# A change to a kernel

A Trainium2 kernel in Tile for eight cores. Each change is traced through the code before it is run; then its result is given, and at the end why.

## The inputs

From the reference program:

~~~python
D_MODEL = 2048
BATCH = 1
SEQ = 256
DEPTH = 2
HEAD_DIM = 128
Q_BLOCK = 128
NORM_EPS = 1e-6
FOX_HEADS = 8
FOX_W = FOX_HEADS * HEAD_DIM
DIFF_HEADS = 4
DIFF_V_DIM = 2 * HEAD_DIM
DIFF_QK_W = DIFF_HEADS * 2 * HEAD_DIM
DIFF_V_W = DIFF_HEADS * DIFF_V_DIM
MLA_HEADS = 8
MLA_Q_RANK = 512
MLA_KV_RANK = 512
MLA_NOPE = 128
MLA_ROPE = 64
MLA_V = 128
ROPE_THETA = 10000.0
MOBA_HEADS = 8
MOBA_W = MOBA_HEADS * HEAD_DIM
MOBA_BLOCK = 256
MOBA_TOPK = 3
MOBA_Q_CHUNK = 16
MEM_LEN = 256
XATTN_HEADS = 4
XATTN_DIM = 128
XATTN_W = XATTN_HEADS * XATTN_DIM
FFN_DIM = 4 * D_MODEL
AB_IN = 3 * FOX_W + FOX_HEADS + 2 * DIFF_QK_W + DIFF_V_W
AB_OUT = FOX_W + DIFF_V_W
CD_IN = MLA_Q_RANK + MLA_KV_RANK + MLA_ROPE + 3 * MOBA_W
CD_OUT = MLA_HEADS * MLA_V + MOBA_W
N_EVEN = (DEPTH + 1) // 2
N_ODD = DEPTH // 2
kernel_name = 'hybrid_fox_diff_mla_moba_trunk'
_drawn_inputs = setup_float32
def setup_float32(seed: int = 0) -> dict:
    key = jax.random.key(0)
    ks = jax.random.split(key, 20)
    nrm = lambda k, shp, sc: jax.random.normal(k, shp, jnp.float32) * sc
    gain = lambda k, shp: 1.0 + 0.02 * jax.random.normal(k, shp, jnp.float32)
    return {
        'x': nrm(ks[0], (BATCH, SEQ, D_MODEL), 1.0),
        'mem': nrm(ks[1], (BATCH, MEM_LEN, D_MODEL), 1.0),
        'mem_norm': gain(ks[2], (D_MODEL,)),
        'mem_wkv': nrm(ks[3], (D_MODEL, 2 * XATTN_W), D_MODEL ** -0.5),
        'norms': gain(ks[4], (DEPTH, 6, D_MODEL)),
        'xattn_wq': nrm(ks[5], (DEPTH, D_MODEL, XATTN_W), D_MODEL ** -0.5),
        'xattn_wo': nrm(ks[6], (DEPTH, XATTN_W, D_MODEL), XATTN_W ** -0.5),
        'ffn_w1': nrm(ks[7], (DEPTH, D_MODEL, FFN_DIM), D_MODEL ** -0.5),
        'ffn_w2': nrm(ks[8], (DEPTH, FFN_DIM, D_MODEL), FFN_DIM ** -0.5),
        'ab_w_in': nrm(ks[9], (N_EVEN, D_MODEL, AB_IN), D_MODEL ** -0.5),
        'ab_w_out': nrm(ks[10], (N_EVEN, AB_OUT, D_MODEL), AB_OUT ** -0.5),
        'fox_b_f': 2.0 + 0.1 * jax.random.normal(ks[11], (N_EVEN, FOX_HEADS), jnp.float32),
        'diff_lambda': nrm(ks[12], (N_EVEN, 4, HEAD_DIM), 0.1),
        'diff_subln': gain(ks[13], (N_EVEN, DIFF_V_DIM)),
        'cd_w_in': nrm(ks[14], (N_ODD, D_MODEL, CD_IN), D_MODEL ** -0.5),
        'cd_w_out': nrm(ks[15], (N_ODD, CD_OUT, D_MODEL), CD_OUT ** -0.5),
        'mla_q_norm': gain(ks[16], (N_ODD, MLA_Q_RANK)),
        'mla_kv_norm': gain(ks[17], (N_ODD, MLA_KV_RANK)),
        'mla_w_uq': nrm(ks[18], (N_ODD, MLA_Q_RANK, MLA_HEADS * (MLA_NOPE + MLA_ROPE)), MLA_Q_RANK ** -0.5),
        'mla_w_ukv': nrm(ks[19], (N_ODD, MLA_KV_RANK, MLA_HEADS * (MLA_NOPE + MLA_V)), MLA_KV_RANK ** -0.5),
    }
def setup_float32(seed=0):
    import zlib
    import numpy as np
    out = dict(_drawn_inputs(seed))
    spreads = {}
    factors = {'fox_b_f': 27.16, 'diff_subln': 4.027, 'mla_q_norm': 8.0, 'mla_kv_norm': 8.0}
    for name, (base, spread) in spreads.items():
        noise = np.random.default_rng([zlib.crc32(name.encode()), seed]).standard_normal(out[name].shape)
        drawn = base * np.exp(spread * noise) if base else spread * noise
        out[name] = __import__('jax').numpy.asarray(drawn.astype(out[name].dtype))
    for name, factor in factors.items():
        out[name] = (out[name] * factor).astype(out[name].dtype)
    return out
def setup_inputs():
    return {k: jnp.asarray(v).astype(jnp.bfloat16) for k, v in setup_float32(0).items()}
~~~

## The kernel

This version passes the check below. Parts that the changes do not touch are left out, as marked.

~~~python
import collections
import contextlib
import math
import ml_dtypes
import numpy as np
import concourse.bass as bass
from concourse import mybir
BF = mybir.dt.bfloat16
FH = mybir.dt.float16
F32 = mybir.dt.float32
ALU = mybir.AluOpType
AF = mybir.ActivationFunctionType
AX = mybir.AxisListType.X
EIGHT = ("core_a", "core_b", "hbm")
GROUPS = [list(range(8))]
NEG = -1e30
LAM_INIT = 0.8 - 0.6 * math.exp(0.0)
SCALE = 128.0 ** -0.5
MLA_SCALE = 192.0 ** -0.5
EPS = 1e-6
CT = 128
NCH = 256 // CT
TS = CT // 8
def input_shard_spec():
    return {
        "mem_wkv": (None, EIGHT),
        "ffn_w1": (None, None, EIGHT),
        "ffn_w2": (None, EIGHT, None),
        "ab_w_out": (None, EIGHT, None),
    }
def _tables():
# ... lines 32 to 34 left out
    def alibi(slope):
        return np.where(keep, -slope * np.abs(rel), NEG)
    bias = np.zeros((8, 128, 768), np.float32)
# ... lines 38 to 53 left out
    fold = np.tile(np.eye(64, dtype=np.float32), (2, 2))
# ... lines 55 to 62 left out
def kernel(tc, ins, outs):
    nc = tc.nc
    V, S, G, T, D = nc.vector, nc.scalar, nc.gpsimd, nc.tensor, nc.sync
# ... lines 66 to 71 left out
    pid = D.partition_id()
    with contextlib.ExitStack() as es:
        cp = es.enter_context(tc.sbuf_pool(name="const", bufs=1))
        wp = es.enter_context(tc.sbuf_pool(name="wts", bufs=1))
        ap = es.enter_context(tc.sbuf_pool(name="act", bufs=1))
        kp = es.enter_context(tc.sbuf_pool(name="work", bufs=1))
        pp = es.enter_context(tc.psum_pool(name="psum", bufs=1))
        def mmps(c, shape, dtype=F32):
            return pp.tile(shape, dtype, name="mm", tag=f"mm{c}", bufs=2)
        def chps(c, shape, dtype=F32):
            return pp.tile(shape, dtype, name="ch", tag=f"ch{c}", bufs=2)
        def first_last(i, n):
            return dict(start=i == 0, stop=i == n - 1)
        clk = {"pe": 0.0, "act": 0.0, "dve": 0.0, "dma": 0.0}
        GAP = {"pe": 0.0, "act": 0.06, "dve": 0.06, "dma": 0.0}
        recent = collections.deque()
        class Thread:
            t, e, bulk, stage, wait, side = 0.0, "dve", False, 0, None, False
        cur = [None]
        def spend(e, cost):
            th = cur[0]
            if th is None:
                return
            end = max(clk[e], th.t + (GAP[e] if th.e == e else 0.17)) + cost
            clk[e] = end
            if not th.side:
                th.t, th.e = end, e
        class Engine:
            def __init__(self, real, e):
                self.real, self.e = real, e
            def __getattr__(self, name):
                fn = getattr(self.real, name)
                def call(out, *args, **kw):
                    ops = [out] + [x for x in args if isinstance(x, bass.AP)]
                    n = max(math.prod(x.shape[1:]) for x in ops)
                    if self.e == "act":
                        spend("act", max(0.11, 0.05 + n * 0.00083))
                    else:
                        half = all(x.dtype != F32 for x in ops)
                        spend("dve", 0.065 + n * (0.0005 if half else 0.00105))
                    return fn(out, *args, **kw)
                return call
        V, S = Engine(nc.vector, "dve"), Engine(nc.scalar, "act")
        @contextlib.contextmanager
        def aside():
            cur[0].side = True
            yield
            cur[0].side = False
        def mm(o, lhsT, rhs, **flags):
            n = math.prod(o.shape[1:]) * (4 if rhs.dtype == F32 else 1)
            while recent and recent[0][0] < clk["pe"] - 3.4:
                recent.popleft()
            warm = sum(x[1] for x in recent) > 3060
            spend("pe", max(0.027, n / (1950.0 if warm else 1200.0)))
            recent.append((clk["pe"], n))
            T.matmul(o, lhsT, rhs, **flags)
        def tr(o, x, eye):
            spend("pe", 0.055)
            T.transpose(o, x, eye)
        def at(t):
            cur[0].t = max(cur[0].t, t)
        done = {}
        def finished(key):
            done[key] = cur[0].t
        def until(key):
            if key not in done:
                cur[0].wait = key
                yield
            at(done[key])
        threads = []
        def spawn(g, t=0.0, bulk=False, stage=0):
            th = Thread()
            th.g, th.t, th.bulk, th.stage = g, t, bulk, stage
            threads.append(th)
        def interleave():
            while threads:
                free = [th for th in threads if th.wait is None or th.wait in done]
                now = [th for th in free if th.t <= clk["pe"] + (0 if th.bulk else 0.25)]
                th = min(now, key=lambda x: (x.bulk, x.stage)) if now else min(free, key=lambda x: x.t)
                th.wait = None
                cur[0] = th
                try:
                    next(th.g)
                except StopIteration:
                    threads.remove(th)
                cur[0] = None
        chain = []
        depth = [4]
        def wload(dst, src):
            one = D.dma_start(out=dst, in_=src)
            if len(chain) >= depth[0]:
                tc.add_manual_dep(
                    one.ins, chain[-depth[0]].name,
                    mybir.DependencyInfo(mybir.DependencyClass.Sync, mybir.DependencyReason.DATA), reason="pace",
                )
            chain.append(one.ins)
            nbytes = 2 * math.prod(dst.shape)
            clk["dma"] = max(clk["dma"], clk["pe"]) + nbytes / 330e3 * (2 if dst.shape[-1] < 256 else 1)
        epsb = cp.tile([128, 1], F32, name="epsb")
        V.memset(epsb[:], EPS)
        zero = cp.tile([128, 1], F32, name="zero")
        V.memset(zero[:], 0.0)
        nc.scalar.preload_act_table_set("natural_log_exp_and_others")
        cb = cp.tile([128, 256], BF, name="cb")
        D.dma_start(out=cb[:], in_=d_cb[:, :])
        ident, fold = cb[:, 0:128], cb[:, 128:256]
        def rows(name, src, tag):
            t = wp.tile([NCH * TS, 2048], BF, name=name, tag=tag)
            v = src.rearrange("(c q) d -> c q d", c=NCH)
            for c in range(NCH):
                D.dma_start(out=t[c * TS:(c + 1) * TS, :], in_=v[c, bass.ds(pid * TS, TS), :])
            return t
        xr = rows("xr", ins["x"][0], "wx2")
        gr = [kp.tile([128, 128], BF, name=f"gr{i}") for i in range(2)]
        nrows = ins["norms"].rearrange("l n (j p) -> (l n j) p", p=128)
        V.memset(gr[1][:], 0.0)
        D.dma_start(out=gr[0][:], in_=nrows[0:128, :])
        consts = cp.tile([128, 4, 128], BF, name="consts")
# ... lines 190 to 192 left out
        onesf = cp.tile([128, 1], F32, name="onesf")
        V.memset(onesf[:], 1.0)
        identh = cp.tile([128, 128], FH, name="identh")
        V.tensor_copy(identh[:], ident)
        wab = ins["ab_w_in"][0].rearrange("(j p) n -> p j n", p=128)
        off = pid * 256 + (pid // 4) * 2056
        wqk = wp.tile([128, 16, 2, 256], BF, name="wqk0", tag="wa")
        wv = wp.tile([128, 16, 264], BF, name="wv0", tag="wb")
        wload(wv[:, :, 256:264], wab[:, :, 3072:3080])
        cf = cp.tile([128, 384], F32, name="cf")
        tri, rope = cf[:, 0:128], cf[:, 128:384]
        tb = cp.tile([128, 3, 256], BF, name="tb")
        sc = cp.tile([128, 32], F32, name="sc")
        bfb = cp.tile([128, 8], BF, name="bfb")
        for g in range(4):
            k = slice(4 * g, 4 * g + 4)
            wload(wqk[:, k, 0, :], wab[:, k, bass.ds(off, 256)])
            wload(wqk[:, k, 1, :], wab[:, k, bass.ds(off + 1024, 256)])
            wload(wv[:, k, 0:256], wab[:, k, bass.ds(off + 2048, 256)])
            if g == 1:
                D.dma_start(out=bfb[:], in_=ins["fox_b_f"][0:1, :].to_broadcast([128, 8]))
                D.dma_start(out=sc[:], in_=d_scal[bass.ds(pid * 128, 128), :])
                D.dma_start(out=cf[:, 0:128], in_=d_cf[:, 0:128])
        D.dma_start(out=tb[:].rearrange("p a k -> p (a k)"), in_=d_bias[bass.ds(pid * 128, 128), :])
        memr = rows("memr", ins["mem"][0], "wy1")
        D.dma_start(out=gr[1][0:64, :], in_=nrows[128:192, :])
        D.dma_start(out=gr[1][64:80, :], in_=ins["mem_norm"].rearrange("(j p) -> j p", p=128))
        D.dma_start(out=gr[1][80:84, :], in_=ins["mla_q_norm"].rearrange("a (j p) -> (a j) p", p=128))
        D.dma_start(out=gr[1][84:88, :], in_=ins["mla_kv_norm"].rearrange("a (j p) -> (a j) p", p=128))
        D.dma_start(out=gr[1][88:90, :], in_=ins["diff_subln"].rearrange("a (j p) -> (a j) p", p=128))
        lamt = kp.tile([128, 512], BF, name="lamt", tag="sb0")
        D.dma_start(out=lamt[:], in_=ins["diff_lambda"].rearrange("a f d -> a (f d)").to_broadcast([128, 512]))
        D.dma_start(out=cf[:, 128:384], in_=d_cf[:, 128:384])
        wo0 = wp.tile([128, 2, 2048], BF, name="wo0", tag="wout")
        wmk = wp.tile([128, 16, 128], BF, name="wmk")
        for g in range(4):
            k = slice(4 * g, 4 * g + 4)
            wload(wmk[:, k], ins["mem_wkv"].rearrange("(j p) n -> p j n", p=128)[:, k])
        def load_wo(t, rows_):
            for j in range(2):
                for n in (slice(0, 1024), slice(1024, 2048)):
                    wload(t[:, j, n], rows_(j)[:, n])
        load_wo(wo0, lambda j: ins["ab_w_out"][0, j * 128:(j + 1) * 128, :])
        wxq, wxo, w1, w2 = [], [[], []], [], []
        def load_xq(l):
            if l == 0:
                big = wp.tile([128, 12, 512], BF, name="wxqa", tag="wx1")
                rest = wp.tile([128, 4, 512], BF, name="wxqb", tag="wx2")
                wxq.append([big[:, k] for k in range(12)] + [rest[:, k] for k in range(4)])
                parts = [big[:, 2 * g:2 * g + 2] for g in range(6)] + [rest[:, 2 * g:2 * g + 2] for g in range(2)]
            else:
                t = wp.tile([128, 16, 512], BF, name="wxq1", tag="wa")
                wxq.append([t[:, k] for k in range(16)])
                parts = [t[:, 2 * g:2 * g + 2] for g in range(8)]
            src = ins["xattn_wq"][l].rearrange("(j p) n -> p j n", p=128)
            for g in range(8):
                wload(parts[g], src[:, 2 * g:2 * g + 2, :])
        def load_xo(l, rows_):
            for j in rows_:
                wxo[l].append(j)
                r = len(wxo[l]) - 1
                for n in (slice(0, 1024), slice(1024, 2048)):
                    wload(j[:, n], ins["xattn_wo"][l, r * 128:(r + 1) * 128, n])
        def load_w1(l):
            t = wp.tile([128, 16, 1024], BF, name=f"w1_{l}", tag="w1")
            src = ins["ffn_w1"][l].rearrange("(j p) n -> p j n", p=128)
            for g in range(16):
                wload(t[:, g, :], src[:, g, :])
            w1.append(t)
        def load_w2(l):
            if l == 0:
                parts = [wp.tile([128, 4, 2048], BF, name="w2a0", tag="wa")]
            else:
                parts = [wp.tile([128, 3, 2048], BF, name="w2a1", tag="wx1"),
                         wp.tile([128, 1, 2048], BF, name="w2d1", tag="wy1")]
            parts += [wp.tile([128, 2, 2048], BF, name=f"w2{t}{l}", tag=f"w{t}") for t in "bc"]
            rows_ = [t[:, k] for t in parts for k in range(t.shape[1])]
            for g in range(16):
                n = slice((g % 2) * 1024, (g % 2 + 1) * 1024)
                wload(rows_[g // 2][:, n], ins["ffn_w2"][l, (g // 2) * 128:(g // 2 + 1) * 128, n])
            w2.append(rows_)
        gt = cp.tile([128, 218], BF, name="gt")
        def gains(i):
            p0 = chps(0, [128, 128], BF)
            tr(p0[:], gr[i][:], ident)
            n = 128 if i == 0 else 90
            V.tensor_copy(gt[:, 128 * i:128 * i + n], p0[:, 0:n])
        def gcol(i):
            return gt[:, 16 * i:16 * i + 16].unsqueeze(2).to_broadcast([128, 16, TS])
        def rsq(dst, src, n, power=-0.5, bias=epsb):
            tmp = kp.tile([128, n], F32, name="lnt", tag=f"lnt{n}", bufs=2)
            S.activation(tmp[:], src, AF.Ln, bias=bias[:])
            S.activation(dst, tmp[:], AF.Exp, scale=power)
        def small(name, c, dtype=F32, bufs=1):
            return kp.tile([128, 16, TS], dtype, name=name, tag=f"{name}{c}", bufs=bufs)
        def meansq(c, src, beside=None):
            sq = small("sq", c, BF)
            S.activation(sq[:], src, AF.Square)
            if beside is not None:
                with aside():
                    beside()
            yield
            st = chps(c, [128, TS])
            for j in range(16):
                mm(st[:], c2048, sq[:, j, :], **first_last(j, 16))
            return st
        def rinv(c, src, extra=None, beside=None):
            st = yield from meansq(c, src, beside)
            if extra is not None:
                t = kp.tile([128, TS], F32, name="msx", tag=f"msx{c}")
                V.tensor_tensor(t[:], st[:], extra[:], ALU.add)
                st = t
            r = kp.tile([128, TS], F32, name="r", tag=f"r{c}", bufs=2)
            rsq(r[:], st[:], TS, bias=epsb if extra is None else zero)
            return r[:].unsqueeze(1).to_broadcast([128, 16, TS])
        H = [None] * NCH
        E4 = [None] * NCH
        def gained(c, gi):
            hg = small("hgh", c, FH)
            V.tensor_tensor(hg[:], H[c][:], gcol(gi), ALU.mult)
            return hg
        def norm(c, src, gi):
            hg = small("hg", c)
            r = yield from rinv(c, src, None, lambda: V.tensor_tensor(hg[:], src, gcol(gi), ALU.mult))
            u = small("u", c, FH, bufs=2)
            V.tensor_tensor(u[:], hg[:], r, ALU.mult)
            return u
        def eps_unscaled(c):
            st = yield from meansq(c, H[c][:])
            ms = kp.tile([128, TS], F32, name="ms", tag=f"ms{c}")
            V.tensor_scalar(ms[:], st[:], EPS, None, ALU.add)
            e4 = kp.tile([128, TS], F32, name="e4", tag=f"e4{c}")
            V.scalar_tensor_tensor(e4[:], ms[:], EPS, ms[:], ALU.mult, ALU.mult)
            return e4
        def update(c, y, gi, extra=None):
            yg = small("yg", c)
            r = yield from rinv(c, y, extra, lambda: V.tensor_tensor(yg[:], y, gcol(gi), ALU.mult))
            yield
            V.tensor_tensor(yg[:], yg[:], r, ALU.mult)
            h = small("h", c, bufs=2)
            V.tensor_tensor(h[:], H[c][:], yg[:], ALU.add)
            H[c] = h
        UA = ap.tile([128, NCH, 8, 16 * TS], FH, name="UA")
        RA = ap.tile([128, NCH, 8, 16 * TS], FH, name="RA")
        LA = ap.tile([128, NCH, 8, CT], FH, name="LA")
        MB = ap.tile([128, 8, 256], FH, name="MB")
        MU_ = [LA[:].rearrange("p c r f -> p (c r f)").rearrange("p (r f) -> p r f", r=8), MB[:]]
        memK = ap.tile([128, 8, 256], FH, name="memK")
        opened = []
        sent = [0]
        def exchange(c, dst, src, **pat):
            cc = opened[0]
            sem = cc.sems[sent[0]]
            sent[0] += 1
            inc = cc.remote_dma_broadcast_einops(dst, src, remote_sem=sem, **pat)
            cc.wait_inc(sem, inc, acquire=[dst])
            th = cur[0]
            cost = 2 * math.prod(dst.shape) / 360e3
            busy = clk["dma"] > th.t
            clk["dma"] = max(clk["dma"], th.t) + cost
            th.t, th.e = th.t + 0.7 + (1.3 if busy else 0) + cost + 0.3, "dma"
        def send_u(c, u, t=None):
            t = UA[:, c] if t is None else t
            exchange(c, t, u[:].rearrange("p j t -> p (j t)"), repeat="R p f -> S p R f")
            return t.rearrange("p r (j t) -> p j r t", t=TS)
        def contiguous(c, U):
            t = kp.tile([128, 16, CT], FH, name="Uc", tag=f"yp{c}")
            for g in range(4):
                k = slice(4 * g, 4 * g + 4)
                with aside():
                    V.tensor_copy(t[:, k, :].rearrange("p j (r t) -> p j r t", t=TS), U[:, k])
            return t
        def project_out(c, w, X, nk, dtype=FH):
            yp = kp.tile([128, 8, 16, TS], dtype, name="yp", tag=f"yp{c}")
            for g in range(4):
                y = mmps(c, [128, 4, CT])
                for j in range(4):
                    for k in range(nk):
                        mm(y[:, j, :], w[k][:, (4 * g + j) * 128:(4 * g + j + 1) * 128], X[:, k, :],
                                 **first_last(j * nk + k, 4 * nk))
                    if nk == 8 or j == 3:
                        yield
                dst, src = yp[:, :, 4 * g:4 * g + 4, :], y[:].rearrange("p j (s t) -> p s j t", t=TS)
                with aside():
                    if g % 2:
                        V.tensor_copy(dst, src)
                    else:
                        S.activation(dst, src, AF.Copy)
            at(clk["dve"])
            R = RA[:, c] if dtype == FH else RA[:, c].bitcast(dtype)
            exchange(c, R, yp[:].rearrange("p s j t -> p s (j t)"), rearrange="R P S F -> S P R F")
            return R
        def total(c, R):
            eye = identh[:] if R.dtype == FH else ident
            y = chps(c, [128, 16, TS])
            for s in range(8):
                mm(y[:].rearrange("p j t -> p (j t)"), eye, R[:, s, :], **first_last(s, 8))
            return y[:]
        def own(t, name, **kw):
            ps = chps(1, [128, 16, NCH * TS])
            for j in range(16):
                mm(ps[:, j, :], t[:, j * 128:(j + 1) * 128], ident[0:NCH * TS, 0:NCH * TS], **first_last(j, 16))
            parts = [small(name, c, **kw) for c in range(NCH)]
            for c, p in enumerate(parts):
                V.tensor_copy(p[:], ps[:, :, c * TS:(c + 1) * TS])
            return parts
        def softmax_pt(c, sb, np_, nk, kb, heads, coefs, fine=True):
            nm = kp.tile([128, heads], F32, name="nm", tag=f"nm{c}")
# ... lines 401 to 403 left out
            P = kp.tile([128, heads, nk], FH, name="P", tag=f"P{c}")
            sm = kp.tile([128, heads], F32, name="sm", tag=f"sm{c}")
# ... lines 406 to 410 left out
            rs = kp.tile([128, heads], F32, name="rs", tag=f"rs{c}")
            V.reciprocal(rs[:np_], sm[:np_])
            dg = kp.tile([128, 4, 128], FH, name="dg", tag=f"dg{c}")
            if coefs is not None:
                cc = kp.tile([128, 2, 2], F32, name="cc", tag=f"cc{c}")
# ... lines 416 to 435 left out
            PT = kp.tile([128, nt, len(terms), np_], FH, name="PT", tag=f"PT{c}")
# ... lines 437 to 439 left out
        memV = ap.tile([128, 2, 4, 128], FH, name="memV")
        qz = [ap.tile([128, 640], FH, name=f"qz{c}") for c in range(NCH)]
        for t in qz:
            G.memset(t[:], 0.0)
        def xattn(c, l):
            u = gained(c, 6 * l + 2)
            r = yield from rinv(c, H[c][:])
            qp = chps(c, [128, 4, TS])
            for i in range(4):
                for k in range(16):
                    mm(qp[:, i, :], wxq[l][k][:, i * 128:(i + 1) * 128], u[:, k, :], **first_last(16 * i + k, 64))
            V.scalar_tensor_tensor(qz[c][:].rearrange("p (i x) -> p i x", i=4)[:, :, 0:TS], qp[:], SCALE,
                                   r[:, 0:4], ALU.mult, ALU.mult)
            yield
            sp = mmps(c, [128, 256])
            for i in range(4):
                mm(sp[:], qz[c][:, i * 128:(i + 1) * 128], memK[:, i, :], **first_last(i, 4))
            PT = yield from softmax_pt(c, sp[:].unsqueeze(1), 128, 256, 128, 1, None)
            o = chps(c, [128, 4, TS])
            n = 0
            for i in range(4):
                for t in range(2):
                    mm(o[:, i, :], memV[:, t, i, :], PT[:, t, 0, 32 * i:32 * i + TS], **first_last(n, 8))
                    n += 1
            ox = kp.tile([128, 4, TS], FH, name="ox", tag=f"ox{c}")
            V.tensor_copy(ox[:], o[:])
            yield
            y = chps(c, [128, 16, TS])
            for j in range(16):
                for i in range(4):
                    mm(y[:, j, :], wxo[l][i][:, j * 128:(j + 1) * 128], ox[:, i, :], **first_last(4 * j + i, 64))
            return y[:]
        def middle(c, l, R):
            yield from update(c, total(c, R), 6 * l + 1)
            y = yield from xattn(c, l)
            yield from update(c, y, 6 * l + 3)
            U = send_u(c, gained(c, 6 * l + 4))
            arrival = cur[0].t
            cur[0].t = clk["dve"]
            E4[c] = yield from eps_unscaled(c)
            at(arrival)
            return U
        def ffn(c, l, U):
            hd = kp.tile([128, 8, CT], BF, name="hd", tag=f"hd{c}")
            for g in range(2):
                hp = mmps(c, [128, 4, CT])
                for m in range(4):
                    for k in range(16):
                        if k == 8:
                            yield
                        mm(hp[:, m, :], w1[l][:, k, (4 * g + m) * 128:(4 * g + m + 1) * 128], U[:, k],
                                 **first_last(16 * m + k, 64))
                    yield
                rl = kp.tile([128, 4, CT], FH, name="rl", tag="rl", bufs=2)
                now = cur[0].t
                S.activation(rl[:], hp[:], AF.Relu)
                V.tensor_tensor(hd[:, 4 * g:4 * g + 4, :], rl[:], rl[:], ALU.mult)
                if g == 0:
                    cur[0].t = now
            yield
            if l:
                yield from until("w2_1")
            return (yield from project_out(c, w2[l], hd, 8, BF))
        QK = ap.tile([128, 4, 256], FH, name="QK")
        VT = ap.tile([CT, NCH, 256], FH, name="VT")
        CUM = ap.tile([CT, 2, 256], F32, name="CUM")
        gsub = cp.tile([128, 2], F32, name="gsub")
        coef = cp.tile([128, 2, 2], F32, name="coef")
        def setup_scalars():
            V.tensor_scalar(gsub[:], gt[:, 216:218], sc[:, 2:3], sc[:, 1:2], ALU.mult, ALU.add)
            lt = kp.tile([128, 2, 128], F32, name="lt", tag="sb1")
            lam4 = lamt[:].rearrange("p (a b d) -> p a b d", a=2, b=2)
            V.tensor_tensor(lt[:], lam4[:, :, 0, :], lam4[:, :, 1, :], ALU.mult)
            ls = cp.tile([128, 2], F32, name="ls")
            V.reduce_sum(ls[:], lt[:], axis=AX)
            le = cp.tile([128, 2], F32, name="le")
            S.activation(le[:], ls[:], AF.Exp)
            lam = cp.tile([128, 1], F32, name="lam")
            V.scalar_tensor_tensor(lam[:], le[:, 0:1], LAM_INIT, le[:, 1:2], ALU.add, ALU.subtract)
            V.scalar_tensor_tensor(
                coef[:].rearrange("p a b -> p (a b)"), sc[:, 8:12], lam[:], sc[:, 4:8], ALU.mult, ALU.add
            )
        def gates(c, Uc):
            cs = slice(c * CT, (c + 1) * CT)
            fg = chps(c, [CT, 8])
            for k in range(16):
                mm(fg[:], Uc[:, k, :], wv[:, k, 256:264], **first_last(k, 16))
            z = kp.tile([CT, 8], F32, name="z", tag="z", bufs=2)
            V.tensor_tensor(z[:], fg[:], bfb[:CT], ALU.add)
            az = kp.tile([CT, 8], F32, name="az", tag="az")
            V.scalar_tensor_tensor(az[:], z[:], -1.0, z[:], ALU.mult, ALU.max)
            ez = kp.tile([CT, 8], F32, name="ez", tag="ez")
            S.activation(ez[:], az[:], AF.Exp, scale=-1.0)
            lz = kp.tile([CT, 8], F32, name="lz", tag="lz")
            S.activation(lz[:], ez[:], AF.Ln, bias=onesf[:CT])
            lf = kp.tile([CT, 8], F32, name="lf", tag="lf")
            V.scalar_tensor_tensor(lf[:], z[:], 0.0, lz[:], ALU.min, ALU.subtract)
            ll = kp.tile([CT, 2, 8], F32, name="ll", tag="ll")
            V.tensor_tensor(ll[:], sc[:CT, 12:28].rearrange("p (a b) -> p a b", a=2),
                            lf[:].unsqueeze(1).to_broadcast([CT, 2, 8]), ALU.mult)
            l2 = kp.tile([CT, 2], F32, name="l2", tag="l2")
            V.reduce_sum(l2[:], ll[:], axis=AX)
            LB = kp.tile([CT, 2, CT], F32, name="LB", tag=f"LB{c}")
# ... lines 543 to 552 left out
        def biases(c):
            nk = CT * (c + 1)
            bias = kp.tile([CT, 2, nk], F32, name="bias", tag=f"bias{c}")
            V.tensor_tensor(bias[:], CUM[:, :, 0:nk], tb[:CT, 0:1, 256 - nk:].to_broadcast([CT, 2, nk]), ALU.add)
            return bias
        ARRIVE = (9.6, 10.5, 13.0, 16.5)
# ... lines 559 to 575 left out
        def scores(c, parts, scales, bias):
# ... lines 577 to 581 left out
            sb = kp.tile([CT, 2, nk], F32, name="sb", tag=f"sb{c}")
# ... lines 583 to 588 left out
        def values(c, PT, v):
            o = chps(c, [128, 2, CT])
            seq = [(j, t) for j in range(2) for t in range(c + 1)]
            for n, (j, t) in enumerate(seq):
                mm(o[:, j, :], v(t, j), PT[:CT, t, j, :], **first_last(n, len(seq)))
            return o
        def attn0(c, bias):
# ... lines 596 to 598 left out
            PT = yield from softmax_pt(c, sb[:], CT, nk, CT, 2, coef[:], False)
            o = values(c, PT, lambda t, j: VT[:, t, j * 128:(j + 1) * 128])
            sq = kp.tile([128, 2, CT], BF, name="osq", tag=f"bias{c}")
            S.activation(sq[:], o[:], AF.Square)
            osb = kp.tile([128, 2, CT], F32, name="osb", tag=f"sb{c}")
# ... lines 604 to 608 left out
            for j in range(2):
                mm(st[:], c256, sq[:, j, :], **first_last(j, 2))
            ro = kp.tile([128, CT], F32, name="ro", tag="ro")
            rsq(ro[:], st[:], CT, sc[:, 0:1])
            og = kp.tile([128, 2, CT], FH, name="og", tag=f"og{c}")
            V.tensor_tensor(og[:], osb[:], ro[:].unsqueeze(1).to_broadcast([128, 2, CT]), ALU.mult)
            yield
            return og
        L1 = {}
        def load_up():
            wuq = MB[:, 0:4, :].bitcast(BF)
            wuk = MB[:, 4:8, :].bitcast(BF)
            suq = ins["mla_w_uq"][0].rearrange("(j p) n -> p j n", p=128)
            wload(wuq[:, :, 0:192], suq[:, :, bass.ds(pid * 192, 192)])
            wload(wuq[:, :, 192:224], suq[:, :, bass.ds(pid * 192 + 160, 32)])
            wload(wuq[:, :, 224:256], suq[:, :, bass.ds(pid * 192 + 128, 32)])
            wload(wuk, ins["mla_w_ukv"][0].rearrange("(j p) n -> p j n", p=128)[:, :, bass.ds(pid * 256, 256)])
            L1.update(wuq=wuq, wuk=wuk)
        def load_mixer1():
            wcd = ins["cd_w_in"][0].rearrange("(j p) n -> p j n", p=128)
            wl = wp.tile([128, 16, 256], BF, name="wl", tag="wy1")
            wm = wp.tile([128, 16, 3, 128], BF, name="wm", tag="wx1")
            quarters = [slice(4 * g, 4 * g + 4) for g in range(4)]
            for k in quarters:
                wload(wl[:, k, 0:128], wcd[:, k, bass.ds(pid * 128, 128)])
            wload(wl[:, :, 128:192], wcd[:, :, 1024:1088])
            wload(wl[:, :, 192:224], wcd[:, :, 1056:1088])
            wload(wl[:, :, 224:256], wcd[:, :, 1024:1056])
            for k in quarters:
                for i in range(3):
                    wload(wm[:, k, i, :], wcd[:, k, bass.ds(pid * 128 + 1088 + 1024 * i, 128)])
            wo1 = wp.tile([128, 2, 2048], BF, name="wo1", tag="wout")
            load_wo(wo1, lambda j: ins["cd_w_out"][0][bass.ds(pid * 128 + 1024 * j, 128), :])
            L1.update(wl=wl, wm=wm, wo1=wo1)
        MQK = ap.tile([128, 2, 256], FH, name="MQK")
        KR = ap.tile([128, 256], FH, name="KR")
        KN = ap.tile([128, 256], FH, name="KN")
        QN = ap.tile([128, 2, 256], FH, name="QN")
        V1 = ap.tile([CT, NCH, 2, 128], FH, name="V1")
        gtf = cp.tile([128, 8], F32, name="gtf")
        wug = []
        def fold_gains():
            V.tensor_copy(gtf[:], gt[:, 208:216])
            t = wp.tile([128, 2, 4, 256], FH, name="wug", tag="wmk")
            wug.extend((t[:, 0], t[:, 1]))
            for i, w in enumerate((L1["wuq"], L1["wuk"])):
                for j in range(4):
                    V.tensor_scalar(wug[i][:, j, :], w[:, j, :], gtf[:, 4 * i + j:4 * i + j + 1], None, ALU.mult)
        def latents(c, U):
            lp = mmps(c, [128, CT])
            for k in range(16):
                if k % 4 == 0 and k:
                    yield
                mm(lp[:], L1["wl"][:, k, 0:128], U[:, k], **first_last(k, 16))
            lg = kp.tile([128, CT], FH, name="lg", tag=f"lg{c}")
            S.activation(lg[:], lp[:], AF.Copy)
            exchange(c, LA[:, c], lg[:], repeat="R p f -> S p R f")
            return LA[:, c]
        def moba_in(c, U):
            cs = slice(c * CT, (c + 1) * CT)
            Uc = contiguous(c, U)
            at(clk["dve"] - 0.6)
            ps = mmps(c, [128, 4, CT])
            for k in range(16):
                if k % 2 == 0:
                    yield
                for m in range(3):
                    w = L1["wl"][:, k, 128:256] if m == 0 else L1["wm"][:, k, m - 1, :]
                    mm(ps[:, m, :], w, U[:, k], **first_last(4 * k + m, 64))
                mm(ps[:, 3, :], Uc[:, k, :], L1["wm"][:, k, 2, :], **first_last(4 * k + 3, 64))
            kb = kp.tile([128, CT], FH, name="kb", tag=f"kb{c}")
            V.tensor_tensor(kb[:], ps[:, 0, :], rope[:, cs], ALU.mult)
            V.tensor_copy(MQK[:, :, cs], ps[:, 1:3, :])
            with aside():
                S.activation(V1[:, c, 1, :], ps[:, 3, :], AF.Copy)
# ... lines 684 to 689 left out
        def mla_up(c, LAT):
            cs = slice(c * CT, (c + 1) * CT)
            sq = kp.tile([128, 8, CT], BF, name="lsq", tag=f"bias{c}")
# ... lines 693 to 699 left out
            ln = kp.tile([128, 2, CT], F32, name="lln", tag=f"sb{c}")
            S.activation(ln[:], sp[:], AF.Ln, bias=epsb[:])
            rr = kp.tile([128, 2, CT], F32, name="lrr", tag=f"lrr{c}")
# ... lines 703 to 716 left out
            col = kp.tile([CT, 1], F32, name="lcol", tag=f"lcol{c}")
# ... lines 718 to 720 left out
            rt = kp.tile([128, CT], F32, name="rt", tag="rt")
# ... lines 722 to 726 left out
        def attn1(c):
            nk = CT * (c + 1)
            cs = slice(c * CT, (c + 1) * CT)
            sb = scores(c, [
                [(QN[:, 0, cs], KN[:, 0:nk]), (QN[:, 1, cs], KR[:, 0:nk])],
                [(MQK[:, 0, cs], MQK[:, 1, 0:nk])],
            ], (MLA_SCALE, SCALE), tb[:CT, 1:3, 256 - nk:])
            PT = yield from softmax_pt(c, sb[:], CT, nk, CT, 2, None)
            o = values(c, PT, lambda t, j: V1[:, t, j, :])
            og = kp.tile([128, 2, CT], FH, name="og", tag=f"og{c}")
            V.tensor_copy(og[:], o[:])
            yield
            return og
        chunks = range(NCH)
        load_xq(0)
        xo0 = [wp.tile([128, 2, 2048], BF, name=f"wxo{i}", tag=f"wy{i + 1}") for i in range(2)]
# ... lines 743 to 745 left out
        def memory():
            at(21.0)
            yield
            gains(1)
            MU = []
            mh = own(memr, "mh")
            for c in chunks:
                MU.append((yield from norm(c, mh[c][:], 12)))
            MU = [send_u(c, MU[c], MU_[c]) for c in chunks]
            arrival = cur[0].t
            with aside():
                setup_scalars()
            finished("scalars")
            at(arrival)
            yield
            mk = kp.tile([128, 256], FH, name="mk")
            kps = chps(1, [128, 256])
            n = 0
            for c in range(NCH):
                for k in range(16):
                    mm(kps[:, c * CT:(c + 1) * CT], wmk[:, k, :], MU[c][:, k], **first_last(n, 16 * NCH))
                    n += 1
            V.tensor_copy(mk[:], kps[:])
            exchange(0, memK[:], mk[:], repeat="R p f -> S p R f")
            yield
            for t in range(2):
                vp = chps(t, [128, 4, 128], FH)
                for i in range(4):
                    tr(vp[:, i, :], memK[:, 4 + i, t * 128:(t + 1) * 128], identh[:])
                V.tensor_copy(memV[:, t], vp[:])
                yield
            finished("mem")
        Ucs = {}
        def forget():
            at(11.5)
            yield
            for c in chunks:
                yield from until(f"Uc{c}")
                yield from gates(c, Ucs[c])
                finished(f"gate{c}")
        def loads():
            def after(key):
                for c in chunks:
                    yield from until(f"{key}{c}")
            yield from until("mem")
            load_up()
            yield from after("mid0_")
            depth[0] = 3
            load_mixer1()
            t = wp.tile([128, 2048], BF, name="wxo2", tag="wx2")
            q = wp.tile([128, 2, 2048], BF, name="wxo3", tag="wy2")
            load_xo(1, [t[:], q[:, 0], q[:, 1]])
            yield from until("ffn0_0")
            fold_gains()
            load_xo(1, [MB[:].rearrange("p k f -> p (k f)").bitcast(BF)])
            finished("mixer1")
            yield from until("ffn0_1")
            load_xq(1)
            load_w1(1)
            finished("x1")
            yield from after("moba")
            load_w2(1)
            finished("w2_1")
        def warm():
            at(2.4)
            cur[0].bulk, cur[0].stage = True, 9
            while clk["pe"] < 9.3:
                yield
                w = chps(1, [128, 128])
                for n in range(3):
                    mm(w[:], ident, ident, start=True, stop=True)
        def trunk(c):
            last = c == NCH - 1
            th = cur[0]
            def bulk(gen):
                th.bulk = True
                got = yield from gen
                th.bulk = False
                return got
# ... lines 825 to 832 left out
            U = send_u(c, (yield from norm(c, H[c][:], 0)))
# ... lines 834 to 841 left out
            if c:
                yield from until(f"kv{c - 1}")
            yield from until("scalars")
            yield from until(f"gate{c}")
            og = yield from attn0(c, biases(c))
            R = yield from bulk(project_out(c, [wo0[:, 0], wo0[:, 1]], og, 2))
            yield
            yield from until("mem")
            U = yield from middle(c, 0, R)
            finished(f"mid0_{c}")
            if c:
                yield from until(f"mid0_{c - 1}")
            th.stage = 1
            R = yield from bulk(ffn(c, 0, U))
            th.stage = 2
            finished(f"ffn0_{c}")
            yield
            yield from update(c, total(c, R), 5, E4[c])
            U = send_u(c, (yield from norm(c, H[c][:], 6)))
            yield
            yield from until("mixer1")
            spawn(moba_in(c, U), cur[0].t, bulk=True, stage=2)
            LAT = yield from latents(c, U)
            yield
            yield from mla_up(c, LAT)
            finished(f"up{c}")
            yield from until(f"moba{c}")
            if c:
                yield from until(f"up{c - 1}")
            og = yield from attn1(c)
            R = yield from bulk(project_out(c, [L1["wo1"][:, 0], L1["wo1"][:, 1]], og, 2))
            yield
            yield from until("x1")
            U = yield from middle(c, 1, R)
            th.stage = 3
            R = yield from bulk(ffn(c, 1, U))
            th.stage = 4
            yield
            yield from update(c, total(c, R), 11, E4[c])
            hb = small("hb", c, BF)
            V.tensor_copy(hb[:], H[c][:])
            yield
            tok = kp.tile([TS, 2048], BF, name="tok", tag=f"yp{c}")
            for g in range(2):
                px = chps(c, [TS, 1024], BF)
                for j in range(8):
                    tr(px[:, j * 128:(j + 1) * 128], hb[:, 8 * g + j, :], ident)
                if g:
                    V.tensor_copy(tok[:, g * 1024:(g + 1) * 1024], px[:])
                else:
                    S.activation(tok[:, g * 1024:(g + 1) * 1024], px[:], AF.Copy)
            ot = UA[:, c].rearrange("p r f -> p (r f)").bitcast(BF)
            exchange(c, ot, tok[:], repeat="R p f -> S (R p) f")
            D.dma_start(out=out[0, c * CT:(c + 1) * CT, :], in_=ot)
            yield
        with tc.manual_schedule(engines={mybir.EngineType.PE, mybir.EngineType.DVE, mybir.EngineType.Activation}):
            opened.append(es.enter_context(tc.collective(
                replica_groups=GROUPS, shared_outs=[UA[:], RA[:], LA[:], MB[:], memK[:]], sems=23)))
            for g in [trunk(c) for c in chunks] + [memory(), forget(), loads(), warm()]:
                spawn(g)
            interleave()
~~~

## The check

Each version is built for the chip and then run in the instruction-level simulator with its race detector on. The run must end, and the outputs must be finite and agree with the reference within bounds. A version can fail by a data race, a semaphore race, a deadlock, NaN or inf, wrong values, a read of memory that it has not written, or a refusal by the build. The simulator fills memory that was never written with NaN and refuses most reads of bytes that still belong to an earlier tile. Tile gives a tile its slot at its first write; tiles of one tag take their slots in the order in which the code first writes them, while other ready work may be reordered; a deadlock over slots is found when the kernel is built. The race detector takes semaphore waits and drains, with what follows from them, as order. Queue order serves between TensorE's matmuls and transposes, except in the row-tile case below; on another engine it does not order a compute instruction's write after an earlier compute instruction's read, whatever the distance. It also counts as data races, when nothing orders them, two engines on one PSUM bank and 32-partition quadrant, reads included; two matmuls from different row tiles of one tiling mode into one bank and quadrant; and two Pool instructions in which different Q7 cores both read or both write the same 16 partitions, the cores being counted from each operand's start partition. A wait on an engine's compute instruction covers its earlier compute instructions. Most reads of SBUF or PSUM bytes last written under another tensor's name are refused, padding included.

## Change 1, to the kernel above

~~~diff
--- before.py
+++ after.py
@@ -199,6 +199,7 @@
         wqk = wp.tile([128, 16, 2, 256], BF, name="wqk0", tag="wa")
         wv = wp.tile([128, 16, 264], BF, name="wv0", tag="wb")
         wload(wv[:, :, 256:264], wab[:, :, 3072:3080])
+        grow = cp.tile([128, 256], BF, name="grow")
         cf = cp.tile([128, 384], F32, name="cf")
         tri, rope = cf[:, 0:128], cf[:, 128:384]
         tb = cp.tile([128, 3, 256], BF, name="tb")
@@ -223,6 +224,7 @@
         lamt = kp.tile([128, 512], BF, name="lamt", tag="sb0")
         D.dma_start(out=lamt[:], in_=ins["diff_lambda"].rearrange("a f d -> a (f d)").to_broadcast([128, 512]))
         D.dma_start(out=cf[:, 128:384], in_=d_cf[:, 128:384])
+        D.dma_start(out=grow[:], in_=ins["norms"][1, 5:6, bass.ds(pid * 256, 256)].to_broadcast([128, 256]))
         wo0 = wp.tile([128, 2, 2048], BF, name="wo0", tag="wout")
         wmk = wp.tile([128, 16, 128], BF, name="wmk")
         for g in range(4):
@@ -332,12 +334,15 @@
             h = small("h", c, bufs=2)
             V.tensor_tensor(h[:], H[c][:], yg[:], ALU.add)
             H[c] = h
-        UA = ap.tile([128, NCH, 8, 16 * TS], FH, name="UA")
+        UX = ap.tile([128, NCH, 8, 16 * TS + 2], FH, name="UX")
+        UA = UX[:, :, :, 0:16 * TS]
+        HB = ap.tile([128, 2048], FH, name="HB")
         RA = ap.tile([128, NCH, 8, 16 * TS], FH, name="RA")
         LA = ap.tile([128, NCH, 8, CT], FH, name="LA")
         MB = ap.tile([128, 8, 256], FH, name="MB")
         MU_ = [LA[:].rearrange("p c r f -> p (c r f)").rearrange("p (r f) -> p r f", r=8), MB[:]]
         memK = ap.tile([128, 8, 256], FH, name="memK")
+        HT = [LA[:].rearrange("p c r f -> p (c r f)"), HB[:]]
         opened = []
         sent = [0]
         def exchange(c, dst, src, **pat):
@@ -474,10 +479,11 @@
             y = yield from xattn(c, l)
             yield from update(c, y, 6 * l + 3)
             U = send_u(c, gained(c, 6 * l + 4))
-            arrival = cur[0].t
-            cur[0].t = clk["dve"]
-            E4[c] = yield from eps_unscaled(c)
-            at(arrival)
+            if l == 0:
+                arrival = cur[0].t
+                cur[0].t = clk["dve"]
+                E4[c] = yield from eps_unscaled(c)
+                at(arrival)
             return U
         def ffn(c, l, U):
             hd = kp.tile([128, 8, CT], BF, name="hd", tag=f"hd{c}")
@@ -499,7 +505,85 @@
             yield
             if l:
                 yield from until("w2_1")
+                return (yield from project_rows(c, hd))
             return (yield from project_out(c, w2[l], hd, 8, BF))
+        def project_rows(c, X):
+            yp = kp.tile([128, 8, 256], BF, name="ypr", tag=f"yp{c}")
+            for g in range(4):
+                y = mmps(c, [128, 512])
+                for k in range(8):
+                    if k % 4 == 0:
+                        yield
+                    mm(y[:], X[:, k, :], w2[1][k][:, g * 512:(g + 1) * 512], **first_last(k, 8))
+                dst = yp[:, 2 * g:2 * g + 2, :].rearrange("p s f -> p (s f)")
+                with aside():
+                    if g % 2:
+                        V.tensor_copy(dst, y[:])
+                    else:
+                        S.activation(dst, y[:], AF.Copy)
+            at(max(clk["dve"], clk["act"]))
+            R = RA[:, c].bitcast(BF)
+            exchange(c, R, yp[:], rearrange="R P S F -> S P R F")
+            return R
+        E4R = [None] * NCH
+        def residual_rows(c, spare):
+            hb = small("hb", c, FH)
+            V.tensor_copy(hb[:], H[c][:])
+            yield
+            tok = spare[0:TS, c, :]
+            for g in range(2):
+                px = chps(c, [TS, 1024], FH)
+                for j in range(8):
+                    tr(px[:, j * 128:(j + 1) * 128], hb[:, 8 * g + j, :], identh[:])
+                if g:
+                    V.tensor_copy(tok[:, g * 1024:(g + 1) * 1024], px[:])
+                else:
+                    S.activation(tok[:, g * 1024:(g + 1) * 1024], px[:], AF.Copy)
+                yield
+            exchange(c, HT[c], tok, repeat="R p f -> S (R p) f")
+            at(cur[0].t + 4.0)
+            yield
+            ss = kp.tile([128, 4], F32, name="ss", tag=f"ss{c}")
+            for g in range(4):
+                n = slice(512 * g, 512 * g + 512)
+                S.activation(spare[:, c, n], HT[c][:, n], AF.Square, accum_out=ss[:, g:g + 1])
+                yield
+            ms = kp.tile([128, 2], F32, name="msr", tag=f"msr{c}")
+            V.reduce_sum(ms[:, 0:1], ss[:], axis=AX)
+            V.tensor_scalar(ms[:, 0:1], ms[:, 0:1], 1 / 2048, EPS, ALU.mult, ALU.add)
+            V.scalar_tensor_tensor(ms[:, 1:2], ms[:, 0:1], EPS, ms[:, 0:1], ALU.mult, ALU.mult)
+            E4R[c] = ms[:, 1:2]
+            finished(f"rows{c}")
+        def finish(c, R):
+            y = chps(c, [128, 256])
+            for s in range(8):
+                mm(y[:], ident, R[:, s, :], **first_last(s, 8))
+            msg = kp.tile([128, 258], BF, name="msg", tag=f"hg{c}")
+            sq = kp.tile([128, 256], BF, name="sqr", tag=f"og{c}")
+            sf = kp.tile([128, 1], F32, name="sf", tag=f"sf{c}")
+            S.activation(sq[:], y[:], AF.Square, accum_out=sf[:])
+            V.tensor_tensor(msg[:, 0:256], y[:], grow[:], ALU.mult)
+            V.tensor_copy(msg[:, 256:257], sf[:])
+            V.tensor_tensor(msg[:, 257:258], sf[:], msg[:, 256:257], ALU.subtract)
+            yield
+            F = UX[:, c].bitcast(BF)
+            exchange(c, F, msg[:], repeat="R p f -> S p R f")
+            yield from until(f"rows{c}")
+            st = kp.tile([128, 2], F32, name="str", tag=f"str{c}")
+            V.reduce_sum(st[:, 0:1], F[:, :, 256:258], axis=mybir.AxisListType.XY)
+            S.activation(st[:, 1:2], st[:, 0:1], AF.Ln, scale=1 / 2048, bias=E4R[c])
+            r = kp.tile([128, 1], F32, name="rr", tag=f"rr{c}")
+            S.activation(r[:], st[:, 1:2], AF.Exp, scale=-0.5)
+            yield
+            o = kp.tile([128, 8, 256], BF, name="orow", tag=f"yp{c}")
+            h = HT[c].rearrange("p (r f) -> p r f", r=8)
+            half = kp.tile([128, 4, 256], FH, name="half", tag=f"hd{c}")
+            S.activation(half[:], F[:, 4:8, 0:256], AF.Copy, scale=r[:])
+            V.scalar_tensor_tensor(o[:, 0:4], F[:, 0:4, 0:256], r[:], h[:, 0:4], ALU.mult, ALU.add)
+            D.dma_start(out=out[0, c * CT:(c + 1) * CT, 0:1024], in_=o[:, 0:4].rearrange("p r f -> p (r f)"))
+            V.tensor_tensor(o[:, 4:8], half[:], h[:, 4:8], ALU.add)
+            D.dma_start(out=out[0, c * CT:(c + 1) * CT, 1024:2048], in_=o[:, 4:8].rearrange("p r f -> p (r f)"))
+            yield
         QK = ap.tile([128, 4, 256], FH, name="QK")
         VT = ap.tile([CT, NCH, 256], FH, name="VT")
         CUM = ap.tile([CT, 2, 256], F32, name="CUM")
@@ -640,11 +724,9 @@
             wo1 = wp.tile([128, 2, 2048], BF, name="wo1", tag="wout")
             load_wo(wo1, lambda j: ins["cd_w_out"][0][bass.ds(pid * 128 + 1024 * j, 128), :])
             L1.update(wl=wl, wm=wm, wo1=wo1)
-        MQK = ap.tile([128, 2, 256], FH, name="MQK")
-        KR = ap.tile([128, 256], FH, name="KR")
-        KN = ap.tile([128, 256], FH, name="KN")
-        QN = ap.tile([128, 2, 256], FH, name="QN")
-        V1 = ap.tile([CT, NCH, 2, 128], FH, name="V1")
+        MQK, KR, KN = QK[:, 0:2, :], QK[:, 2, :], QK[:, 3, :]
+        QN = CUM[:, 0, :].bitcast(FH).rearrange("p (a b) -> p a b", a=2)
+        V1 = CUM[:, 1, :].bitcast(FH).rearrange("p (c a b) -> p c a b", c=NCH, a=2)
         gtf = cp.tile([128, 8], F32, name="gtf")
         wug = []
         def fold_gains():
@@ -758,7 +840,7 @@
             finished("scalars")
             at(arrival)
             yield
-            mk = kp.tile([128, 256], FH, name="mk")
+            mk = kp.tile([128, 256], FH, name="mk", tag="og1")
             kps = chps(1, [128, 256])
             n = 0
             for c in range(NCH):
@@ -873,30 +955,18 @@
             yield
             yield from until("x1")
             U = yield from middle(c, 1, R)
+            if last:
+                spare = wp.tile([128, NCH, 2048], FH, name="spare", tag="wout")
+                for i in chunks:
+                    spawn(residual_rows(i, spare), cur[0].t, stage=3.5)
             th.stage = 3
             R = yield from bulk(ffn(c, 1, U))
             th.stage = 4
             yield
-            yield from update(c, total(c, R), 11, E4[c])
-            hb = small("hb", c, BF)
-            V.tensor_copy(hb[:], H[c][:])
-            yield
-            tok = kp.tile([TS, 2048], BF, name="tok", tag=f"yp{c}")
-            for g in range(2):
-                px = chps(c, [TS, 1024], BF)
-                for j in range(8):
-                    tr(px[:, j * 128:(j + 1) * 128], hb[:, 8 * g + j, :], ident)
-                if g:
-                    V.tensor_copy(tok[:, g * 1024:(g + 1) * 1024], px[:])
-                else:
-                    S.activation(tok[:, g * 1024:(g + 1) * 1024], px[:], AF.Copy)
-            ot = UA[:, c].rearrange("p r f -> p (r f)").bitcast(BF)
-            exchange(c, ot, tok[:], repeat="R p f -> S (R p) f")
-            D.dma_start(out=out[0, c * CT:(c + 1) * CT, :], in_=ot)
-            yield
+            yield from finish(c, R)
         with tc.manual_schedule(engines={mybir.EngineType.PE, mybir.EngineType.DVE, mybir.EngineType.Activation}):
             opened.append(es.enter_context(tc.collective(
-                replica_groups=GROUPS, shared_outs=[UA[:], RA[:], LA[:], MB[:], memK[:]], sems=23)))
+                replica_groups=GROUPS, shared_outs=[UX[:], RA[:], LA[:], MB[:], memK[:], HB[:]], sems=25)))
             for g in [trunk(c) for c in chunks] + [memory(), forget(), loads(), warm()]:
                 spawn(g)
             interleave()
~~~

### Trace

1. Hunks in diff order.
 - `grow`, [128,256] BF in `cp`, with a broadcast load of `norms[1,5]`, columns `pid*256`.
 - `UX` [128,2,8,258] replaces the tile `UA`, which becomes a view; `HB` is new; `HT` = views of `LA` and `HB`.
 - `middle` computes `E4` only for `l == 0`.
 - `ffn` of layer 1 calls `project_rows` (tag `yp{c}`, PSUM `mm{c}`).
 - `residual_rows` (tags `hb`, `ss`, `msr`, PSUM `ch{c}`) and `finish` (tags `hg`, `og`, `sf`, `str`, `rr`, `yp`, `hd`).
 - `MQK/KR/KN` become views of `QK`; `QN/V1` become views of `CUM`; `mk` takes tag `og1`.
 - `trunk`: `spare` under tag `wout`, two spawned threads, new tail; `sems` 23 to 25.
 Left out partly: gates, attn0, inproj0, mla_up, moba_in, scores, softmax_pt, trunk.

2. `grow`: `bass.ds(pid*256,256)` on a [1,2048] row. Core s receives columns s*256 in `project_rows`, and row [1,5] is gain 11 of the old `update(..., 11, ...)`. One D DMA writes all 128 partitions before `finish` reads. Matches.

3. `UX` view. `t = UA[:, c]` is [128,8,256] with r stride 258; `t.rearrange("p r (j t) -> p j r t")` gives strides 16, 258, 1. A matmul operand `U[:, k]` is [128,8,16], partitions from dim 0. 516 bytes per r keeps 2-byte alignment. Columns 256:258 are first written by the last exchange, into `F = UX[:, c].bitcast(BF)`, all 258 columns. No earlier reader touches them.

4. Semaphore count. Old exchanges: first send 2, MU 2, memK 1, then ten steps reduce to project_out 0 (2), mid 0 (2), ffn 0 (2), send 1 (2), latents (2), project_out 1 (2), mid 1 (2), ffn 1 (2), final (2): 5 + 18 = 23. New: `residual_rows` adds 2, the final pair remains in `finish`. 25 equals `sems=25`.

5. `project_rows` values. `mm(y[:], X[:, k, :], w2[1][k][:, g*512:(g+1)*512])`: lhsT [128 f,128 tokens], rhs [128,512], output [128,512] F32 = 2 KiB, one bank. g=0 fills slices 0 and 1, g=3 slices 6 and 7. Two `mm{c}` slots serve g=0..3: g=2 waits for the ACT copy of g=0, which is issued before it; g=3 for the DVE copy of g=1. No slot cycle. Token order is r*16+t, so the partition is the token in the chunk.

6. `residual_rows`. For g=0 and g=1, j=0..7, `tr(px[:, j*128...], hb[:, 8*g+j, :], identh[:])` puts [128,16] to [16,128]; FH into an FH tile of 1024*2 = 2 KiB, one bank. The exchange places core R on partitions 16R..16R+15, the same token order as step 5. `spare[0:TS, c, :]` is written by ACT (0:1024) and DVE (1024:2048), so the source is fully written.

7. Does the Square write into `spare[:, c, n]` race with the exchange still reading partitions 0 to 15? It is a write after a read on the same tile, which the framework tracks per access; it adds the wait. Square also reads `HT[c]`, which waits for arrival. Values: |H| is a few units, its square stays far under the fp16 limit, and the sum leaves in F32 through `accum_out`.

8. May a peer still read `LA` when `HT[0]` is overwritten remotely? The sender has passed `middle(1, 1, R)`, so it holds every core's chunk 1 attention output. Each peer issued that after `until("up0")` and its own `mla_up`, and its output derives from `KN` and `V1` for both chunks, hence from its `LA` reads. Ordered by data. `HB` has no earlier user. `UX[:, c]` is rewritten only after the peers' ffn partials for that chunk arrived, which consumed U.

9. `spare` on tag `wout`. It follows `wo0`, `wo1`. Could a `wo1` read come later in code, trunk 0 lagging? Both trunks wait on `x1`; trunk 0 precedes trunk 1 in the thread list at equal stage, and trunk 1 spends a whole `middle` after its own projection. Chunk 0's projection and its `H[0]` update should therefore be issued first. The omitted lines leave the exact schedule unseen, a small residual risk.

10. `mk` on `og1`: 512 bytes each. If `og1` were written first and `mk` came before chunk 1's projection, DVE could block on itself. `finished("scalars")` records the arrival time, which `at(done[key])` imposes on attn0; memory resumes at the same time and issues its 32 matmuls and the copy without a yield. `og` in attn0(1) comes only after scores, softmax and values, with yields between. So `mk` is first, released by its exchange, and `og1` waits for a DMA only.

11. Aliases. `QK` is last read by attn0(1) scores, and `CUM` by `biases(1)`. Layer 1 writes follow `until("mixer1")`, which follows `after("mid0_")` for both chunks; so all are earlier in code and the tile tracks the reads. `CUM[:, 0, :].bitcast(FH)` is 512 elements = 2x256; `CUM[:, 1, :]` = 2x2x128. The views belong to the same tile names, so no foreign-name read, and layer 1 writes what the former tiles received.

12. `finish`. y is read by ACT (Square) and DVE (mult): the same PSUM bank, but one tensor, and the framework serializes a same-bank pair of engines. One PSUM tensor operand each; `grow` is SBUF. The residue `sf - bf16(sf)` is sent beside it; XY sums 16 values into F32. `Ln(st/2048 + E4R)`, then exp of -0.5 times it, equals the old rinv with e4 = EPS*ms*ms, and ms = ss/2048 + EPS. `until(f"rows{c}")` precedes the read of `E4R[c]` and `HT[c]`. Here Ln, Exp, Square and Copy use the preloaded set.

13. Slots of `finish`: `msg` 516 bytes in `hg{c}` (1024); `half` 2 KiB in `hd{c}` (2 KiB); `orow` 4 KiB in `yp{c}` (4 KiB), after the `ypr` exchange. `half` follows the matmuls that produced R. Both output DMAs read halves of `o`: 0:4 written by one instruction, 4:8 by the other. No cycle.

14. Space: `HB` 4096, `grow` 512, `UX` 64 and ten small tiles about 320 are added; the five layer 1 tiles (4096) and `mk` (512) go. Net growth is near 384 bytes, and the total cannot be formed from the printed lines.

15. Weighing. Nothing found is a fault. The riskiest new access is the remote overwrite of `LA` as `HT[0]`, closed by `middle(c, 1, R)` depending on every peer's projection after `mla_up`. Remaining doubt lies in the schedule of `spare` and in the tight space. A pass is expected.

Verdict before the run: it passes the check (chance of passing: 77 in 100).

### Result

The version passed the check.

## Why change 1 passed

A near version produced NaN or inf:

~~~text
concourse.bass_interp.WorkerFailure: Worker process crashed during simulation: 3 (exit code 1), 4 (exit code 1), 6 (exit code 1)
Worker 3 raised bass_rust.NonfiniteError: msg_3587 has 1 nan elements, 0.0030281007751937986%
(The other workers' errors are in this exception's `raised`, and on stderr.)
~~~

From that version to this one:

~~~diff
--- before.py
+++ after.py
@@ -561,6 +561,9 @@
             msg = kp.tile([128, 258], BF, name="msg", tag=f"hg{c}")
             sq = kp.tile([128, 256], BF, name="sqr", tag=f"og{c}")
-            S.activation(sq[:], y[:], AF.Square, accum_out=msg[:, 256:258].bitcast(F32))
+            sf = kp.tile([128, 1], F32, name="sf", tag=f"sf{c}")
+            S.activation(sq[:], y[:], AF.Square, accum_out=sf[:])
             V.tensor_tensor(msg[:, 0:256], y[:], grow[:], ALU.mult)
+            V.tensor_copy(msg[:, 256:257], sf[:])
+            V.tensor_tensor(msg[:, 257:258], sf[:], msg[:, 256:257], ALU.subtract)
             yield
             F = UX[:, c].bitcast(BF)
@@ -568,5 +571,5 @@
             yield from until(f"rows{c}")
             st = kp.tile([128, 2], F32, name="str", tag=f"str{c}")
-            V.reduce_sum(st[:, 0:1], F[:, :, 256:258].bitcast(F32).rearrange("p r f -> p (r f)"), axis=AX)
+            V.reduce_sum(st[:, 0:1], F[:, :, 256:258], axis=mybir.AxisListType.XY)
             S.activation(st[:, 1:2], st[:, 0:1], AF.Ln, scale=1 / 2048, bias=E4R[c])
             r = kp.tile([128, 1], F32, name="rr", tag=f"rr{c}")
~~~

The near version broke at the pair of extra columns in `msg`, which must carry an F32 sum inside a BF tile. The near version wrote `accum_out=msg[:, 256:258].bitcast(F32)`, so columns 256 and 257 each held half the bits of a float. The low half is arbitrary, and read as bf16 it is NaN when its exponent bits are all ones and its mantissa is not zero: 254 of 65536 patterns, about 0.39%.

The message fits: `msg_3587` has one NaN element, and 1 / (128 × 258) = 1 / 33024 = 0.0030281%. The message gives no column, but the repair leaves the line that writes `msg[:, 0:256]` as it was and passes, and the high half of a finite float is never NaN as bf16, which leaves a low half. That the simulator judged the elements of `msg` as bf16 here comes from the message.

This version stores numbers instead. `V.tensor_copy(msg[:, 256:257], sf[:])` writes the rounded sum and `V.tensor_tensor(msg[:, 257:258], sf[:], msg[:, 256:257], ALU.subtract)` its remainder, both finite bf16 values. `V.reduce_sum(st[:, 0:1], F[:, :, 256:258], axis=mybir.AxisListType.XY)` adds all 16 into F32, so most of the precision survives.

The other large risk, overwriting `LA` as `HT[0]`, did no harm: the residual threads are spawned after `middle(c, 1, R)` of the last chunk, whose partial sums follow every peer's `mla_up`.

On a chip. No chip run of this version is shown, and a pass in the simulator leaves that open.

The trace in hindsight. The forecast was right. Step 12 decided it: it traced the rounded sum plus residue to the XY sum, but did not say why the split is needed, namely that raw float bits in a BF tile can read as NaN.

Step 4 is false in "ten steps reduce": nine steps of two exchanges follow the first five (project_out, middle, ffn, send, latents, project_out, middle, ffn, final), and 9 × 2 = 18 gives the 23 stated.

Step 8 goes too far in "Ordered by data": the rows sent into `HT[0]` are made from `H[0]` alone, so that they follow chunk 1's partial sums rests on the order in which the engines are issued their work after `middle(1, 1, R)`.

Step 9 rested on a guess about the issue order of the `wo1` reads, with trunk lines left out; steps 8, 10 and 11 lean on left-out parts of `mla_up`, `attn0` and `scores`. The pass settles the doubts over `spare` on `wout` and over space in step 14.

To carry over. When a change packs an F32 value into spare columns of a bf16 tile, check whether the halves can be NaN where they are read or sent as bf16; a rounded value plus its remainder avoids this.
